# A change to a kernel

A Trainium2 kernel in raw Bass. Each change is traced through the code before it is run; then its result is given, and at the end why.

## The inputs

From the reference program:

~~~python
D_MODEL = 2048
BATCH = 1
SEQ = 256
DEPTH = 1
DEC_BATCH = 8
DEC_SEQ = 8
PAST_LEN = 2048
PAGE_SIZE = 128
MIX_WIDTH = D_MODEL
POOL_WIDTH = MIX_WIDTH // 2
POOL_WINDOWS = (2, 4, 8, 16)
POOL_GROUPS = len(POOL_WINDOWS)
POOL_GROUP_DIM = POOL_WIDTH // POOL_GROUPS
POOL_CACHE = max(POOL_WINDOWS) - 1
HG_WIDTH = MIX_WIDTH - POOL_WIDTH
HG_HEAD_DIM = 128
HG_HEADS = HG_WIDTH // HG_HEAD_DIM
CHUNK = 16
D_FF = ((8 * D_MODEL // 3 + 255) // 256) * 256
IN_COLS = POOL_WIDTH + 4 * HG_WIDTH
EPS = 1e-6
kernel_name = "hybrid_pool_hgrn2_decode_step"
_drawn_inputs = setup_inputs
def setup_inputs(seed: int = 0) -> dict:
    key = jax.random.key(seed)
    ks = jax.random.split(key, 20)
    nrm = lambda k, s, sc: jax.random.normal(k, s, jnp.float32) * sc
    return {
        "x_prompt": nrm(ks[0], (BATCH, SEQ, D_MODEL), 1.0),
        "x_sample": nrm(ks[1], (DEC_BATCH, DEC_SEQ, D_MODEL), 1.0),
        "cache_pool": nrm(ks[2], (DEPTH, DEC_BATCH, POOL_CACHE, POOL_WIDTH), 1.0),
        "state_hgrn": nrm(ks[3], (DEPTH, DEC_BATCH, HG_HEADS, HG_HEAD_DIM, HG_HEAD_DIM), 0.3),
        "lb_param": nrm(ks[4], (DEPTH + 1, HG_WIDTH), 0.1),
        "norm1": 1.0 + nrm(ks[5], (DEPTH, D_MODEL), 0.02),
        "w_in": nrm(ks[6], (DEPTH, D_MODEL, IN_COLS), D_MODEL ** -0.5),
        "w_pool": nrm(ks[7], (DEPTH, POOL_GROUPS, POOL_GROUP_DIM, POOL_GROUP_DIM), POOL_GROUP_DIM ** -0.5),
        "pool_scale": 1.0 + nrm(ks[8], (DEPTH, POOL_WIDTH), 0.02),
        "hg_norm": 1.0 + nrm(ks[9], (DEPTH, HG_WIDTH), 0.02),
        "w_o": nrm(ks[10], (DEPTH, MIX_WIDTH, D_MODEL), MIX_WIDTH ** -0.5),
        "norm2": 1.0 + nrm(ks[11], (DEPTH, D_MODEL), 0.02),
        "w_gate": nrm(ks[12], (DEPTH, D_MODEL, D_FF), D_MODEL ** -0.5),
        "w_up": nrm(ks[13], (DEPTH, D_MODEL, D_FF), D_MODEL ** -0.5),
        "w_down": nrm(ks[14], (DEPTH, D_FF, D_MODEL), D_FF ** -0.5),
        "norm_f": 1.0 + nrm(ks[15], (D_MODEL,), 0.02),
    }
def setup_inputs(seed=0):
    import zlib
    import numpy as np
    out = dict(_drawn_inputs(seed))
    spreads = {}
    factors = {'pool_scale': 5.481, 'hg_norm': 7.692, 'norm2': 4.665, 'norm_f': 2.739}
    for name, (base, spread) in spreads.items():
        noise = np.random.default_rng([zlib.crc32(name.encode()), seed]).standard_normal(out[name].shape)
        drawn = base * np.exp(spread * noise) if base else spread * noise
        out[name] = __import__('jax').numpy.asarray(drawn.astype(out[name].dtype))
    for name, factor in factors.items():
        out[name] = (out[name] * factor).astype(out[name].dtype)
    return out
~~~

## The kernel

This version passes the check below. Parts that the changes do not touch are left out, as marked.

~~~python
from contextlib import ExitStack
import concourse.bass as bass
from concourse import mybir
F32 = mybir.dt.float32
F32R = mybir.dt.float32r
BF16 = mybir.dt.bfloat16
U32 = mybir.dt.uint32
ALU = mybir.AluOpType
ACT = mybir.ActivationFunctionType
MUL, ADD, SUB = ALU.mult, ALU.add, ALU.subtract
P = 128
D = 2048
KD = D // P
HD = D // 2
TP, NB, TS = 256, 8, 8
NS = NB * TS
HB, HS = NB // 2, NS // 2
N = TP + NS
CH = 128
NC = TP // CH
PW = 1024
WINDOWS = (2, 4, 8, 16)
NG = len(WINDOWS)
GC = PW // NG
CACHE = max(WINDOWS) - 1
HEADS = 8
FF = 5632
KF = FF // P
BLOCKS = 4
KB = KF // BLOCKS
# ... lines 31 to 40 left out
C_END = C_IC + NG * 16
# ... lines 42 to 44 left out
QSTEP = 32
F0 = O0 + KD
PER_BLOCK = 2 * KB + KD
PUTS = LP + LS + 2
def constant_table(np):
# ... lines 50 to 61 left out
    for b in range(HB):
        for copy in range(3):
            c[copy * HS + b * TS:copy * HS + (b + 1) * TS, C_BM + b] = 1
    for g, w in enumerate(WINDOWS):
        c[:, C_IC + 16 * g:C_IC + 16 * g + 16] = 1 / np.minimum(np.arange(16) + 1, w).astype(np.float32)
    return c
def hybrid_kernel(nc, cache_pool, state_hgrn, w_in, w_pool, w_o, w_gate, w_up, w_down,
# ... lines 69 to 75 left out
    with ctx:
# ... lines 77 to 83 left out
        def sem(name):
            return ctx.enter_context(nc.semaphore(name))
# ... lines 86 to 106 left out
        wp, cache_t, st_new = passing([
            ("wp", [P, NG, 2, GC], F32), ("cache_t", [NB * CACHE, PW], F32), ("st", [NS + CACHE, PW], F32)])
# ... lines 109 to 131 left out
                ("po_hi", N), ("po_lo", N), ("wp_hi", GC), ("wp_lo", GC))])
        late = ExitStack()
        vv, = region(late, [("vv", [P, N], F32)])
        tm, qm = region(late, [("tm", [P, 3, P], F32), ("qm", [P, NB * QSTEP], F32)])
        vt, kt = region(late, [("vt", [P, 3, P], F32), ("kt", [P, 2, P], F32)])
        sc, scs = region(late, [("sc", [P, NC, CH], F32), ("scs", [P, P], F32)])
        s0, sn = region(late, [("s0", [P, NB, P], F32), ("sn", [P, NB, P], F32)])
        k3, v3 = region(late, [("k3", [P, 2, P], F32R), ("v3", [3 * HS, 2, P], F32R)])
        vm, = region(late, [("vm", [P, 2, HB, P], F32R)])
        s1, s2, dg = region(late, [("s1", [P, P], F32), ("s2", [P, P], F32), ("dg", [P, N], F32)])
        late.close()
        early.close()
        bank = [ctx.enter_context(nc.psum_tensor(f"bank{i}", [P, 512], F32)) for i in range(8)]
        zb, (SA, SB, SC, TV, TK, OT) = bank[:2], bank[2:]
        ident = cst[:, C_ID:C_ID + P]
        def pcol(name, i):
            at = 0
            for n, r in PARAMS:
                if n == name:
                    return par[:, bass.ds(i + at, 1)]
                at += r
        CHUNKS = ((0, 2), (2, 4), (4, 6), (6, 8), (8, 10), (10, 12), (12, 14), (14, 16))
        BEHIND = (1, 3, 5, 7, 9, 11, 13)
        raw_loaded = [sem("raw_loaded0"), sem("raw_loaded1")]
        hi_ready, lo_ready, piece_used, unit_read = (sem(n) for n in ("hi_ready", "lo_ready", "piece_used", "unit_read"))
        ident_loaded, masks_loaded, par_loaded, wp_loaded, cache_loaded, s0_loaded = (
            sem(n) for n in ("ident_loaded", "masks_loaded", "par_loaded", "wp_loaded",
                             "cache_loaded", "s0_loaded"))
        x_loaded = [sem(f"x_loaded{chunk}") for chunk in range(len(CHUNKS))]
        w_first = [sem(f"w_first{chunk}") for chunk in range(len(CHUNKS))]
        w2_loaded = [sem("w2_loaded0"), sem("w2_loaded1")]
        first_hi, first_lo, w3_loaded = (sem(n) for n in ("first_hi", "first_lo", "w3_loaded"))
        fill_done, lb_max, lb_exp, lb_ready = (
            sem(n) for n in ("fill_done", "lb_max", "lb_exp", "lb_ready"))
        dve_link, newton_step = sem("dve_link"), sem("newton_step")
# ... lines 167 to 174 stand in the diff
        zf_tanh, f_ready, prod_ready, q_ready, qr_ready, qm_ready, kx_ready, km_ready = (
            sem(n) for n in ("zf_tanh", "f_ready", "prod_ready", "q_ready", "qr_ready", "qm_ready", "kx_ready",
                             "km_ready"))
        v_tr, k_tr, vt_ready, kt_ready, vm_ready, sc_mm, sc_put, put_go = (
            sem(n) for n in ("v_tr", "k_tr", "vt_ready", "kt_ready", "vm_ready", "sc_mm", "sc_put", "put_go"))
        v3_hi, v3_lo, k3_lo = (sem(n) for n in ("v3_hi", "v3_lo", "k3_lo"))
        st_mm, s1_ready, s2_ready, s2_stored, sdec_ready, sn_mm, sn_ready, sn_stored = (
            sem(n) for n in ("st_mm", "s1_ready", "s2_ready", "s2_stored", "sdec_ready", "sn_mm", "sn_ready", "sn_stored"))
        o_mm, o_squared, o_std, o_rec, o_scaled, o_back = (
            sem(n) for n in ("o_mm", "o_squared", "o_std", "o_rec", "o_scaled", "o_back"))
        g_act, gated, gm_hi, gm_lo, oss_fill, qm_zero = (
            sem(n) for n in ("g_act", "gated", "gm_hi", "gm_lo", "oss_fill", "qm_zero"))
        x1_sq, x1_acc, h2_hi, h2_lo = (sem(n) for n in ("x1_sq", "x1_acc", "h2_hi", "h2_lo"))
        ffn_mean, gate_act, hid_ready, hid_hi, hid_lo = (
            sem(n) for n in ("ffn_mean", "gate_act", "hid_ready", "hid_hi", "hid_lo"))
        yg_ready, x2_sq, x2_acc, last_sq, y_mean, y_scaled, y_diag, y_spread = (
            sem(n) for n in ("yg_ready", "x2_sq", "x2_acc", "last_sq", "y_mean", "y_scaled", "y_diag", "y_spread"))
        block = ctx.enter_context(nc.Block())
        def after(eng, semaphore, value):
            if not isinstance(value, int) or value > 0:
                eng.wait_ge(semaphore, value)
        HALF = ((0, 8), (8, 16))
        def first_raw(chunk):
            both = raw[:, :, :].rearrange("p s x -> p (s x)")[:, 2 * CHUNKS[chunk][0] * P:2 * CHUNKS[chunk][1] * P]
            return both.rearrange("p (k u c) -> p k u c", u=2, c=P)
        def side_by_side(w, chunk):
            return w[:, :, CHUNKS[chunk][0] * P:CHUNKS[chunk][1] * P].rearrange("p u (k c) -> p k u c", c=P)
        HALF_D = ((0, 8), (8, KB))
        Y_TOKENS = (0, P, N - P)
        Y_PIECES = ((0, 2), (2, 4), (4, 7), (7, 10), (10, 13), (13, 16))
        def blocks_of(ap, level, n):
            return ap[:, 0:n].rearrange("p (m a j) -> p m a j", a=2, j=2 ** level)
        def times(level, n, lo, t0=0):
            m, m0 = n // 2 ** (level + 1), t0 // 2 ** (level + 1)
            return tl[level][:, m0:m0 + m, lo:lo + 2].unsqueeze(3).to_broadcast([P, m, 2, 2 ** level])
# ... lines 210 to 216 left out
        def spaced(ap):
            return ap.rearrange("p (g t) -> p g t", t=HS)[:, :, 0:2 * TS]
# ... lines 219 to 225 left out
        def facing(ap, level, j):
            size = 2 ** (level + 1)
            return bass.AP(ap.tensor, ap.offset + HS * j + 2 ** level,
                           [ap.ap[0], [CH + HS * (CH // HS - 1 - 2 * j), NC], [size, HS // size], [1, 2 ** level]])
        def facing_out(ap, level, j):
            return bass.AP(ap.tensor, ap.offset + HS // 2 * j,
                           [ap.ap[0], [(CH + HS * (CH // HS - 1 - 2 * j)) // 2, NC], [2 ** level, HS // 2 ** (level + 1)],
# ... lines 233 to 250 left out
        def _(sp):
# ... lines 252 to 265 left out
            for p, tiles in enumerate(HALF):
# ... lines 267 to 277 left out
            with sp.Fori(0, HEADS) as h:
                for j, part in enumerate((2, 1, 3, 4)):
                    load(H0 + 4 * h + j, j % 2, win_v, (0, KD), part * PW + h * P)
# ... lines 281 to 283 left out
            with sp.Fori(0, BLOCKS) as b:
                with sp.Fori(0, KB) as j:
                    for k, view in enumerate((wg_v, wu_v)):
# ... lines 287 to 295 left out
        def _(pe):
            def unit(n, par_, rhs, halves=HALF, between=(None, None), tile_wait=None,
# ... lines 298 to 300 left out
                for p, (k0, k1) in enumerate(halves):
# ... lines 302 to 353 left out
            def cache_tiles(g):
                pe.wait_ge(ident_loaded, 16)
                pe.wait_ge(cache_loaded, 16)
                after(pe, cache_in, g)
# ... lines 358 to 361 left out
                last.then_inc(cache_tr, 1)
            def pool_states(g):
                pe.wait_ge(tails_ready, g + 1)
# ... lines 365 to 367 left out
                last.then_inc(st_tr, 1)
            def pool_product(g):
                pe.wait_ge(po_hi_s, 2 * g + 2)
                pe.wait_ge(po_lo_s, 2 * g + 2)
                for ct, bk in enumerate((SA, SB)):
                    if g >= 1:
                        pe.wait_ge(mp_lo_s, 2 * (g - 1) + ct + 1)
# ... lines 375 to 403 left out
            def rec_scores(r, n):
# ... lines 405 to 409 left out
                pe.wait_ge(mp_lo_s, HEADS)
# ... lines 411 to 414 left out
                def level(bk, at, l):
                    for j in range(CH // HS):
                        keys_of = km[l][:, HS * j:HS * (j + 1)]
                        rows = bk[HS * j:HS * (j + 1), at:at + P]
# ... lines 419 to 432 left out
                for c in range(NC):
                    for j in range(CH // HS):
                        t0 = c * CH + HS * (CH // HS - 1 - j if c else j)
                        pe.matmul(SA[HS * j:HS * (j + 1), t0:t0 + HS], kx0[:, c * CH + HS * j:c * CH + HS * (j + 1)],
                                  zq[:, t0:t0 + HS], start=True, stop=True)
                for i in range(2):
                    t0 = TP + HS * i
                    pe.matmul(SA[HS * i:HS * (i + 1), t0:t0 + HS], ks[0][:, HS * i:HS * (i + 1)],
                              zq[:, t0:t0 + HS], start=True, stop=True)
                for l in range(LS):
                    for i in range(2):
                        t0, at = TP + HS * i, N + 32 * l + HS // 2 * i
                        last = pe.matmul(SA[HS * i:HS * (i + 1), at:at + HS // 2].rearrange("p (m j) -> p m j", j=2 ** l),
                                         ks[l][:, HS * i:HS * (i + 1)], right_half(qr[l][:, t0:t0 + HS], l),
# ... lines 447 to 455 left out
            def rec_s0(r):
# ... lines 457 to 459 left out
                for i in range(2):
                    for j in range(NB // 2):
                        b = 2 * j + i
                        at = QSTEP * b - TS * i
                        last = pe.matmul(out[j * HS:(j + 1) * HS, :], qm[:, at:at + HS], s0[:, b, :], start=False,
                                         stop=(i == 1))
                last.then_inc(o_mm, 1)
            def rec_state(r):
# ... lines 468 to 470 left out
                for c in range(NC):
                    last = pe.matmul(SC[:, c * P:(c + 1) * P], kt[:, c, :], vt[:, c, :], start=True, stop=True)
                last.then_inc(st_mm, 1)
            def rec_out(r):
# ... lines 475 to 477 left out
                pe.matmul(OT[:, 0:P], sc[:, 0, :], vt[:, 0, :], start=True, stop=True)
                pe.matmul(OT[:, P:TP], sc[:, 1, :], vt[:, 1, :], start=True, stop=False)
                pe.matmul(OT[:, P:TP], qr[LP][:, CH:TP], s1[:, :], start=False, stop=True)
                pe.matmul(OT[:, TP:TP + P], scs[:, :], vt[:, 2, :], start=True, stop=False)
# ... lines 482 to 484 left out
                for i, bk in enumerate((SA, SB)):
                    last = pe.matmul(bk[:, :].rearrange("p (b v) -> p b v", v=P), k3[:, i, :], vm[:, i, :, :],
# ... lines 487 to 493 left out
            def first_head_mid():
                pool_states(NG - 1)
                pool_product(2)
            unit(H0, 0, a_rhs, between=(first_head_mid, None))
            unit(H0 + 1, 1, a_rhs)
            unit(H0 + 2, 0, a_rhs, between=(lambda: pool_product(NG - 1), None))
            def scored_late(n, par_, r):
                unit(n, par_, a_rhs, between=(None, lambda: rec_scores(r, n)))
            def state_and_out(n, par_, r):
                unit(n, par_, a_rhs, between=(lambda: rec_state(r), lambda: rec_out(r)))
            def turned_early(n, par_, r):
                unit(n, par_, a_rhs, between=(lambda: rec_back(r), None))
            scored_late(H0 + 3, 1, 0)
            with pe.Fori(0, HEADS - 1) as i:
                state_and_out(H0 + 4 * i + 4, 0, i)
                unit(H0 + 4 * i + 5, 1, a_rhs)
                turned_early(H0 + 4 * i + 6, 0, i)
                scored_late(H0 + 4 * i + 7, 1, i + 1)
            def part_of(j, k0, k1, used=0):
                for k in range(k0, k1):
                    if k % 8 == 0:
                        pe.wait_ge(hi_ready, 2 * (O0 + j) + k // 8 - 3)
                        pe.wait_ge(lo_ready, 2 * (O0 + j) + k // 8 - 3)
                    r_hi, r_lo = m_rhs(k)
                    cols = slice(k * P, (k + 1) * P)
                    out = zb[j][:, 0:N]
                    pe.matmul(out, whi[:, j, cols], r_hi, start=(k == 0), stop=False)
                    pe.matmul(out, whi[:, j, cols], r_lo, start=False, stop=False)
                    last = pe.matmul(out, wlo[:, j, cols], r_hi, start=False, stop=(k == KD - 1))
                if used:
                    last.then_inc(piece_used, used)
            own = KD - 1
            pe.wait_ge(unit_read, O0 - 1)
            pe.wait_ge(mp_lo_s, HEADS)
            pe.wait_ge(gm_hi, HEADS - 1)
            pe.wait_ge(gm_lo, HEADS - 1)
            part_of(0, 0, 8, used=1)
            rec_state(HEADS - 1)
# ... lines 532 to 544 stand in the diff
            def a2_tile(k):
                pe.wait_ge(h2_hi, k + 1)
                pe.wait_ge(h2_lo, k + 1)
            def rms_second():
                pe.wait_ge(x1_acc, KD)
                pe.matmul(TV[:, 0:N], ones[:, :], acc[:, :], start=True, stop=True).then_inc(stat_mm, 1)
            def ffn(b, first, final):
                n0 = F0 + PER_BLOCK * b
                if first:
                    unit(n0, 0, a_rhs, between=(rms_second, None), tile_wait=a2_tile)
                    unit(n0 + 1, 1, a_rhs)
                with pe.Fori(1 if first else 0, KB) as j:
                    unit(n0 + 2 * j, 0, a_rhs)
                    unit(n0 + 2 * j + 1, 1, a_rhs)
                nd = n0 + 2 * KB
                def h_tile(k):
                    pe.wait_ge(hid_hi, KB * b + k + 1)
                    pe.wait_ge(hid_lo, KB * b + k + 1)
                unit(nd, 0, h_rhs, HALF_D, tile_wait=h_tile)
                unit(nd + 1, 1, h_rhs, HALF_D)
                with pe.Fori(1, KD // 2 - 1 if final else KD // 2) as j:
                    for k in range(2):
                        unit(nd + 2 * j + k, k, h_rhs, HALF_D)
                if final:
                    def square_columns(squares, first):
                        for c, t0 in enumerate(Y_TOKENS):
                            last = pe.matmul(TV[:, 0:3], squares[:, t0:t0 + P], pick[:, 2 - c:5 - c],
                                             start=first and c == 0, stop=not first and c == 2)
                        return last
                    def early_sum():
                        pe.wait_ge(x2_acc, KD - 1)
                        square_columns(acc, True)
                    unit(nd + KD - 2, 0, h_rhs, HALF_D)
                    unit(nd + KD - 1, 1, h_rhs, HALF_D, between=(None, early_sum))
                    pe.wait_ge(last_sq, 1)
                    square_columns(sq, False).then_inc(stat_mm, 1)
# ... lines 581 to 587 left out
        def _(act):
            def split_hi(n, par_, halves=HALF):
                act.wait_ge(raw_loaded[par_], 8 * (n - par_) - 16)
                for p, tiles in enumerate(halves):
                    hi_piece(n, par_, p, tiles)
# ... lines 593 to 605 left out
            def cache_copy(g):
                act.wait_ge(cache_tr, g + 1)
                after(act, pooled_ready, g - 1)
                act.wait_ge(pad_zero, 1)
# ... lines 610 to 613 left out
                last.then_inc(cache_in, 1)
# ... lines 615 to 638 left out
            split_hi(U0 + 4, 0)
# ... lines 640 to 643 left out
            def tail_copy(g):
                act.wait_ge(unit_read, U0 + 2 * g + 2)
                act.wait_ge(cache_in, g + 1)
                after(act, st_tr, g)
# ... lines 648 to 653 left out
                last.then_inc(tails_ready, 1)
            def state_copy(g):
                act.wait_ge(st_tr, g + 1)
                act.activation(st_new[:, g * TP:(g + 1) * TP], TK[0:NS + CACHE, 0:TP], ACT.Copy).then_inc(st_copied, 1)
            def pool_split(g):
                act.wait_ge(wp_loaded, 16)
                after(act, pool_mm, 2 * g)
                act.activation(wp_hi[:, :, :], wp[:, g, :, :], ACT.Copy).then_inc(po_hi_s, 1)
                act.wait_ge(pooled_ready, g + 1)
                act.activation(po_hi[:, :, :], pooled[:, :, :], ACT.Copy).then_inc(po_hi_s, 1)
            def pool_hi(g):
                for ct, bk in enumerate((SA, SB)):
# ... lines 666 to 669 left out
            split_hi(U0 + 5, 1)
# ... lines 671 to 676 left out
            split_hi(U0 + 6, 0)
# ... lines 678 to 687 left out
            split_hi(U0 + 8, 0)
# ... lines 689 to 705 left out
            def sample_rows(t3, bk, copies):
                for copy in copies:
                    for i in range(2):
                        last = act.activation(t3[copy * HS:(copy + 1) * HS, i, :], bk[i * HS:(i + 1) * HS, TP:TP + P],
                                              ACT.Copy)
                return last
            def rec_tokens(r):
# ... lines 713 to 715 left out
                sample_rows(k3, TK, (0, 2)).then_inc(kt_ready, 1)
                act.wait_ge(v_tr, r + 1)
                act.activation(vt[:, 0:2, :], TV[:, 0:TP].rearrange("p (c v) -> p c v", c=2), ACT.Copy)
                act.activation(vt[0:NS, 2, :], TV[0:NS, TP:TP + P], ACT.Copy).then_inc(vt_ready, 1)
# ... lines 720 to 750 left out
            def rec_stores(r):
                act.wait_ge(s2_ready, r + 1)
                act.dma_start(hgrn_prompt[0, 0, bass.ds(r, 1), :, :].rearrange("o k v -> k (o v)"), s2[:, :])\
                   .then_inc(s2_stored, 16)
                act.wait_ge(sn_ready, r + 1)
                act.dma_start(hgrn_sample[0, :, bass.ds(r, 1), :, :].rearrange("b o k v -> k (b o) v"), sn[:, :, :])\
                   .then_inc(sn_stored, 16)
            def gate_split(h):
                act.wait_ge(gated, h + 1)
                act.activation(bh_hi[:, h, :], ga[:, :], ACT.Copy).then_inc(gm_hi, 1)
            def turn(n, h, r):
                rec_tokens(r)
                silu_g(r, n - 1)
                decayed(r)
                split_hi(n + 1, 1)
                forget(h, n)
                split_hi(n + 2, 0)
                rec_squares(r)
                load_s0(h)
                rec_stores(r)
                rec_scale(r)
                silu_q(h, n + 1)
                split_hi(n + 3, 1)
                gate_split(r)
            split_hi(H0 + 1, 1)
            tail_copy(NG - 1)
            state_copy(NG - 1)
            act.wait_ge(st_copied, NG)
            act.dma_start(pool_sample[0, :, CACHE - TS:CACHE, :], st_new[0:NS, :]).then_inc(out_done, 16)
            act.dma_start(pool_prompt[0, 0], st_new[NS:NS + CACHE, :]).then_inc(out_done, 16)
            act.wait_ge(t_ones, 1)
            act.activation(warm[:, 0:1], epst[:, 0:1], ACT.Silu)
            pool_hi(2)
            forget(0, H0)
            split_hi(H0 + 2, 0)
            pool_split(NG - 1)
# ... lines 787 to 793 stand in the diff
            with act.Fori(0, HEADS - 1) as i:
                turn(H0 + 4 * i + 4, i + 1, i)
                split_hi(H0 + 4 * i + 8, 0)
            rec_tokens(HEADS - 1)
            silu_g(HEADS - 1, O0 - 1)
            decayed(HEADS - 1)
            split_hi(O0 + 1, 1)
            act.activation(warm[:, 0:1], epst[:, 0:1], ACT.Sqrt)
            rec_squares(HEADS - 1, silu_next=False)
            act.wait_ge(raw_loaded[0], 8 * (O0 + 2) - 16)
            hi_piece(O0 + 2, 0, 0, HALF[0])
            rec_scale(HEADS - 1)
            rec_stores(HEADS - 1)
            gate_split(HEADS - 1)
            hi_piece(O0 + 2, 0, 1, HALF[1])
            def h2_part(j):
                act.wait_ge(unit_read, O0 + j + 1)
                act.activation(a_hi[:, j, :], x1[:, j, :], ACT.Copy, scale=pcol("norm2", j)).then_inc(h2_hi, 1)
            h2_part(0)
            h2_part(1)
            with act.Fori(1, KD // 2) as i:
                for k in range(2):
                    split_hi(O0 + 1 + 2 * i + k, 1 - k)
                    h2_part(2 * i + k)
            def silu(n):
                act.wait_ge(unit_read, n + 1)
                act.activation(sg[:, :], zg[:, :], ACT.Silu).then_inc(gate_act, 1)
            def hidden_hi(c, j):
                act.wait_ge(hid_ready, c + 1)
                act.activation(h_hi[:, j, :], hid[:, :], ACT.Copy).then_inc(hid_hi, 1)
            def ffn(b, first, final):
                n0 = F0 + PER_BLOCK * b
                def pair(j, halves):
                    split_hi(n0 + 2 * j + 1, 1)
                    silu(n0 + 2 * j)
                    split_hi(n0 + 2 * j + 2, 0, halves)
                    hidden_hi(KB * b + j, j)
                if first:
                    split_hi(n0 + 1, 1)
                    act.wait_ge(stat_mm, 1)
                    act.activation(sg[:, :], TV[:, 0:N], ACT.Sqrt, bias=epst[:, 0:1], scale=1.0 / D).then_inc(rms_std, 1)
                    act.activation(hid[:, :], TV[:, 0:N], ACT.Identity, bias=epst[:, 0:1], scale=1.0 / D)\
                       .then_inc(ffn_mean, 1)
                    silu(n0)
                    split_hi(n0 + 2, 0)
                    hidden_hi(0, 0)
                with act.Fori(1 if first else 0, KB - 1) as j:
                    pair(j, HALF)
                pair(KB - 1, HALF_D)
                nd = n0 + 2 * KB
                def y_part(j):
                    act.wait_ge(unit_read, nd + j + 1)
                    act.activation(yg[:, j, :], x1[:, j, :], ACT.Copy, scale=pcol("norm_f", j)).then_inc(yg_ready, 1)
                if not final:
                    with act.Fori(0, KD // 2 - 1) as j:
                        split_hi(nd + 2 * j + 1, 1, HALF_D)
                        split_hi(nd + 2 * j + 2, 0, HALF_D)
                    split_hi(nd + KD - 1, 1, HALF_D)
                    split_hi(nd + KD, 0)
                else:
# ... lines 854 to 869 stand in the diff
                    act.activation(ystat[:, 0, :], TV[:, 0:3], ACT.Sqrt, bias=epst[:, 0:1]).then_inc(rms_std, 1)
                    act.activation(ystat[:, 1, :], TV[:, 0:3], ACT.Identity, bias=epst[:, 0:1]).then_inc(y_mean, 1)
            ffn(0, True, False)
            with act.Fori(1, BLOCKS - 1) as b:
                ffn(b, False, False)
            ffn(BLOCKS - 1, False, True)
            store_turned(act, 1)
        @block.vector
        def _(dve):
            links = [0]
            def link(ins):
                links[0] += 1
                ins.then_inc(dve_link, 1)
                dve.wait_ge(dve_link, links[0])
            def split_lo(n, par_, halves=HALF):
                for p, tiles in enumerate(halves):
                    lo_piece(n, par_, p, tiles)
            def lo_piece(n, par_, p, tiles):
                dve.wait_ge(hi_ready, 2 * n + p - 3)
                cols = slice(tiles[0] * P, tiles[1] * P)
                dve.tensor_tensor(wlo[:, par_, cols], raw[:, par_, cols], whi[:, par_, cols].bitcast(F32), SUB)\
                   .then_inc(lo_ready, 1)
            def done(n):
                dve.wait_ge(piece_used, 2 * n + 2)
            def scaled(n, par_, out):
                done(n)
                return dve.tensor_tensor(out, zb[par_][:, 0:N], rbc[:, :], MUL)
            def turned(n, par_):
                done(n)
                z = zb[par_]
                dve.tensor_tensor(vv[:, 0:CH], z[:, 0:CH], rbc[:, 0:CH], MUL)
                dve.tensor_tensor(second_turned(vv), z[:, CH:TP], rbc[:, CH:TP], MUL)
                return dve.tensor_tensor(vv[:, TP:N], z[:, TP:N], rbc[:, TP:N], MUL)
            def split_rest(out_lo, src, out_hi):
                return dve.tensor_tensor(out_lo, src, out_hi.bitcast(F32), SUB)
            dve.memset(ones[:, :], 1.0).then_inc(fill_done, 1)
# ... lines 906 to 967 left out
            dve.wait_ge(pad_zero, 1)
            def u_part(ft):
# ... lines 970 to 974 left out
                after(dve, pooled_ready, g - 1)
                after(dve, tails_ready, g - 1)
# ... lines 977 to 982 left out
            def pool_means(g):
                win = (wa, wb, wa, wb)[g]
                inv = 1.0 / WINDOWS[g]
                dve.wait_ge(win_ready, g + 1)
                after(dve, po_hi_s, 2 * g)
                after(dve, po_lo_s, 2 * g)
                dve.tensor_tensor(pooled[:, :, 0:16], win[:, :, CACHE:CACHE + 16],
                                  cst[:, C_IC + 16 * g:C_IC + 16 * g + 16].unsqueeze(1).to_broadcast([P, 2, 16]),
                                  MUL).then_inc(fix_ready, 1)
# ... lines 992 to 998 left out
                dve.wait_ge(fix_ready, g + 1)
                dve.tensor_tensor(pooled[:, :, 0:16], pooled[:, :, 0:16], uu[:, g % 2, :, CACHE:CACHE + 16], SUB)\
                   .then_inc(pooled_ready, 1)
            def pool_split(g):
                dve.wait_ge(po_hi_s, 2 * g + 1)
                dve.tensor_tensor(wp_lo[:, :, :], wp[:, g, :, :], wp_hi[:, :, :].bitcast(F32), SUB).then_inc(po_lo_s, 1)
                dve.wait_ge(po_hi_s, 2 * g + 2)
                split_rest(po_lo[:, :, :], pooled[:, :, :], po_hi[:, :, :]).then_inc(po_lo_s, 1)
            def pool_lo(g):
                for ct, bk in enumerate((SA, SB)):
                    j = 2 * g + ct
                    dve.wait_ge(mp_hi_s, j + 1)
                    dve.scalar_tensor_tensor(out=bp_lo[:, j, :], in0=bk[:, 0:N], scalar=pcol("pool_scale", j),
                                             in1=bp_hi[:, j, :].bitcast(F32), op0=MUL, op1=SUB).then_inc(mp_lo_s, 1)
# ... lines 1013 to 1047 left out
            def queries(h):
# ... lines 1049 to 1053 left out
                for l in range(LP):
                    n = N if l < LS - 1 else TP
                    dve.wait_ge(qr_ready, (LP + 1) * h + l + 1)
                    if l == LS - 1:
                        dve.tensor_tensor(qm[:, :].rearrange("p (b t) -> p b t", t=QSTEP)[:, :, 0:TS]
# ... lines 1059 to 1065 left out
            def rec_scores(r):
# ... lines 1067 to 1072 left out
                def put_level(bk, at_, l):
                    put(right_half(sc[:, :, :].rearrange("p c t -> p (c t)"), l), mask(C_MP + l * P, P, l),
# ... lines 1075 to 1080 left out
                put(sc[:, :, :], cst[:, C_ID:C_ID + NC * P].bitcast(U32).rearrange("p (c t) -> p c t", c=NC),
                    SA[:, 0:TP].rearrange("p (c t) -> p c t", c=NC))
                put(spaced(scs[0:NS, :]), ident[0:NS, 0:NS].bitcast(U32).rearrange("p (g t) -> p g t", t=2 * TS),
                    SA[0:NS, TP:N].rearrange("p (g t) -> p g t", t=2 * TS))
                for l in range(LS):
                    at = C_MS + 32 * l
                    put(spaced_half(scs[0:NS, :], l), grouped(cst[0:NS, at:at + 32].bitcast(U32), l),
# ... lines 1088 to 1091 left out
            def rec_sample_lo(r):
                for copy, t3, bk, ready, signal in ((2, v3, TV, v3_hi, v3_lo), (1, k3, TK, kt_ready, k3_lo)):
                    dve.wait_ge(ready, r + 1)
                    for i in range(2):
                        last = split_rest(t3[copy * HS:(copy + 1) * HS, i, :], bk[i * HS:(i + 1) * HS, TP:TP + P],
                                          t3[0:HS, i, :])
# ... lines 1098 to 1105 left out
            def rec_sample_state(r):
                dve.wait_ge(sn_mm, r + 1)
                dve.wait_ge(sdec_ready, r + 1)
                for i, bk in enumerate((SA, SB)):
                    part = sn[:, 4 * i:4 * i + 4, :]
                    last = dve.tensor_tensor(part, part, bk[:, :].rearrange("p (b v) -> p b v", v=P), ADD)
# ... lines 1112 to 1121 left out
            def rec_gate(r, src):
# ... lines 1123 to 1126 left out
                own = ga[:, TP:N].rearrange("p (g t) -> p g t", t=2 * TS)
                dve.scalar_tensor_tensor(out=own, in0=samples, scalar=pcol("hg_norm", r), in1=own,
                                         op0=MUL, op1=MUL).then_inc(gated, 1)
            def gate_lo(r):
                dve.wait_ge(gm_hi, r + 1)
                split_rest(bh_lo[:, r, :], ga[:, :], bh_hi[:, r, :]).then_inc(gm_lo, 1)
            def values(n, par_):
                done(n)
                turned(n, par_).then_inc(unit_read, 1)
            def turn(n, h, r):
                scaled(n - 1, 1, zf[:, :]).then_inc(unit_read, 1)
                rec_scores(r)
                rec_sample_lo(r)
                rec_state(r)
                split_lo(n + 1, 1)
                dve.wait_ge(g_act, r + 1)
                scaled(n, 0, zf[:, :]).then_inc(unit_read, 1)
                rec_sample_state(r)
                products(h)
                split_lo(n + 2, 0)
                rec_newton(r)
                scaled(n + 1, 1, zq[:, :]).then_inc(unit_read, 1)
                split_lo(n + 3, 1)
                queries(h)
                dve.wait_ge(o_back, r + 1)
                rec_gate(r, turned_bank())
                gate_lo(r)
                values(n + 2, 0)
            split_lo(H0 + 1, 1)
            pool_lo(2)
            scaled(H0, 0, zf[:, :]).then_inc(unit_read, 1)
            split_lo(H0 + 2, 0)
            pool_means(NG - 1)
            pool_split(NG - 1)
            dve.wait_ge(t_ones, 1)
            products(0)
            scaled(H0 + 1, 1, zq[:, :]).then_inc(unit_read, 1)
            split_lo(H0 + 3, 1)
# ... lines 1165 to 1180 stand in the diff
            scaled(O0 - 1, 1, zf[:, :]).then_inc(unit_read, 1)
            rec_scores(HEADS - 1)
            rec_sample_lo(HEADS - 1)
            rec_state(HEADS - 1)
            split_lo(O0 + 1, 1)
            rec_newton(HEADS - 1)
            rec_sample_state(HEADS - 1)
            lo_piece(O0 + 2, 0, 0, HALF[0])
            dve.wait_ge(o_back, HEADS)
            rec_gate(HEADS - 1, turned_bank())
            gate_lo(HEADS - 1)
            def mixed_sum(j, k):
                done(O0 + j)
                dve.tensor_tensor(x1[:, j, :], x1[:, j, :], zb[k][:, 0:N], ADD).then_inc(unit_read, 1)
            def mixed_lo(j):
                dve.wait_ge(h2_hi, j + 1)
                dve.scalar_tensor_tensor(out=a_lo[:, j, :], in0=x1[:, j, :], scalar=pcol("norm2", j),
                                         in1=a_hi[:, j, :].bitcast(F32), op0=MUL, op1=SUB).then_inc(h2_lo, 1)
            mixed_sum(0, 0)
            lo_piece(O0 + 2, 0, 1, HALF[1])
            mixed_sum(1, 1)
            mixed_lo(0)
            mixed_lo(1)
            with dve.Fori(1, KD // 2) as i:
                for k in range(2):
                    split_lo(O0 + 1 + 2 * i + k, 1 - k)
                    mixed_sum(2 * i + k, k)
                    mixed_lo(2 * i + k)
            def ffn(b, first, final):
                n0 = F0 + PER_BLOCK * b
                def up(n, c, j):
                    scaled(n, 1, zu[:, :]).then_inc(unit_read, 1)
                    dve.wait_ge(unit_read, n + 1)
                    dve.wait_ge(gate_act, c + 1)
                    dve.tensor_tensor(hid[:, :], zu[:, :], sg[:, :], MUL).then_inc(hid_ready, 1)
# ... lines 1216 to 1236 left out
                pair(KB - 1, HALF_D)
                nd = n0 + 2 * KB
                def down(j, par_):
                    done(nd + j)
                    dve.tensor_tensor(x1[:, j, :], x1[:, j, :], zb[par_][:, 0:N], ADD).then_inc(unit_read, 1)
                def down_pair(j):
                    split_lo(nd + 2 * j + 1, 1, HALF_D)
                    down(2 * j, 0)
                    split_lo(nd + 2 * j + 2, 0, HALF_D)
# ... lines 1246 to 1248 left out
                split_lo(nd + KD - 1, 1, HALF_D)
                down(KD - 2, 0)
                if not final:
                    split_lo(nd + KD, 0)
# ... lines 1253 to 1275 left out
        def _(pool):
            for q in range(2):
                last = pool.memset(uu[:, q, :, 0:CACHE], 0.0)
            last.then_inc(pad_zero, 1)
# ... lines 1280 to 1282 left out
            last.then_inc(t_ones, 1)
            steps = 0
            for g, w in enumerate(WINDOWS):
                pool.wait_ge(unit_read, U0 + 2 * g + 2)
                pool.wait_ge(cache_in, g + 1)
                after(pool, pooled_ready, g)
                src, dst, spare, first = uu[:, g % 2], wa, wb, 1
                span = 1
                while span < w:
# ... lines 1292 to 1294 left out
                    if span < w:
                        ins.then_inc(win_step, 1)
                        steps += 1
                        pool.wait_ge(win_step, steps)
                    else:
                        ins.then_inc(win_ready, 1)
                    src, dst, spare, first = dst, spare, dst, first + span
            def rec_sample(r):
                pool.wait_ge(v3_lo, r + 1)
                after(pool, sn_mm, r)
                shape = [3 * HS, HB, P]
                for i in range(2):
                    last = pool.tensor_tensor(vm[0:3 * HS, i, :, :], v3[:, i:i + 1, :].bitcast(F32).to_broadcast(shape),
                                              cst[0:3 * HS, C_BM:C_BM + HB].unsqueeze(2).to_broadcast(shape), MUL)
                last.then_inc(vm_ready, 1)
            def keys(h):
                pool.wait_ge(f_ready, h + 1)
                after(pool, sc_mm, 3 * h)
                after(pool, k_tr, h)
                spans = [(lambda ap: ap[:, 0:CH], 0, CH, 0), (second_turned, CH, CH, 1)]
                for part, t0, n in [s[:3] for s in spans] + [(lambda ap: ap[:, TP:N], TP, NS)]:
                    last = pool.tensor_tensor(part(kx0).rearrange("p (m a) -> p m a", a=2),
                                              ones[:, 0:1].unsqueeze(2).to_broadcast([P, n // 2, 2]),
                                              tl[0][:, t0 // 2:(t0 + n) // 2, 1:3], SUB)
                last.then_inc(kx_ready, 1)
                for l in range(LP):
                    src, m = (kp if l else kx0), CH // 2 ** (l + 1)
                    one = ones[:, 0:1].unsqueeze(2).unsqueeze(3).to_broadcast([P, NC, m, 2 ** l])
                    pool.wait_ge(kx_ready, (LP + 1) * h + l + 1)
                    pool.tensor_tensor(km[l][:, :].rearrange("p (m a j) -> p a m j", a=2, j=2 ** l),
                                       left_halves(src[:, :], l), one, MUL).then_inc(km_ready, 1)
                    if l:
                        pool.wait_ge(prod_ready, LP * h + l)
                        pool.wait_ge(km_ready, LP * h + l + 1)
                    for part, t0, n, c in spans:
                        if l:
                            firsts = half_of(part(kp), l, 0)
                            last = pool.tensor_tensor(firsts, firsts,
                                                      tl[l][:, c * m:(c + 1) * m, 2:3].to_broadcast([P, m, 2 ** l]), MUL)
                        else:
                            last = pool.tensor_tensor(blocks_of(part(kp), 0, CH), blocks_of(part(kx0), 0, CH),
                                                      times(0, CH, 2, t0), MUL)
                    if l < LS:
                        last = pool.tensor_tensor(blocks_of(ks[l + 1], l, NS), blocks_of(ks[l], l, NS),
                                                  times(l, NS, 2, TP), MUL)
                    last.then_inc(kx_ready, 1)
# ... lines 1341 to 1346 stand in the diff
                rec_sample(h)
            pool.wait_ge(gm_lo, HEADS)
            pool.memset(acc[:, :], 0.0).then_inc(acc_zero, 1)
            pool.wait_ge(acc_zero, 1)
            with pool.Fori(0, KD) as j:
                pool.wait_ge(unit_read, O0 + j + 1)
                pool.tensor_tensor(sq[:, :], x1[:, j, :], x1[:, j, :], MUL).then_inc(x1_sq, 1)
                pool.wait_ge(x1_sq, j + 1)
                pool.tensor_tensor(acc[:, :], acc[:, :], sq[:, :], ADD).then_inc(x1_acc, 1)
                pool.wait_ge(x1_acc, j + 1)
            pool.wait_ge(stat_mm, 1)
            pool.memset(acc[:, :], 0.0).then_inc(acc_zero, 1)
            pool.wait_ge(acc_zero, 2)
            nd = F0 + PER_BLOCK * (BLOCKS - 1) + 2 * KB
            def x2_squares(j):
                pool.wait_ge(unit_read, nd + j + 1)
                pool.tensor_tensor(sq[:, :], x1[:, j, :], x1[:, j, :], MUL).then_inc(x2_sq, 1)
                pool.wait_ge(x2_sq, j + 1)
                pool.tensor_tensor(acc[:, :], acc[:, :], sq[:, :], ADD).then_inc(x2_acc, 1)
                pool.wait_ge(x2_acc, j + 1)
            with pool.Fori(0, KD // 2 - 1) as i:
                for k in range(2):
                    x2_squares(2 * i + k)
            x2_squares(KD - 2)
INS = ["cache_pool", "state_hgrn", "w_in", "w_pool", "w_o", "w_gate", "w_up", "w_down"]
OUTS = [(P, KD, N), (1, 1, CACHE, PW), (1, 1, HEADS, P, P), (1, NB, CACHE, PW), (1, NB, HEADS, P, P)]
def kernel(**inputs):
    import numpy as np
    import concourse.bacc as bacc
    from concourse.bass_utils import run_bass_kernel_spmd as run
    nc = bacc.Bacc("TRN2", target_bir_lowering=False, num_devices=1)
    arrays = {f"in_{name}": np.ascontiguousarray(inputs[name]) for name in INS}
    arrays["in_consts"] = constant_table(np)
    tokens = np.concatenate([inputs["x_prompt"].reshape(TP, D), inputs["x_sample"].reshape(NS, D)])
    arrays["in_x_turned"] = np.ascontiguousarray(tokens.T.reshape(KD, P, N).transpose(1, 0, 2))
    first_two = inputs["w_in"][0][:, 0:2 * P].reshape(KD, P, 2 * P)
# ... lines 1383 to 1388 left out
    args += [nc.dram_tensor(f"out_{i}", s, F32, kind="ExternalOutput").ap() for i, s in enumerate(OUTS)]
# ... lines 1390 to 1394 left out
~~~

## The check

Each version is built for the chip and then run in the instruction-level simulator with its race detector on. The run must end, and the outputs must be finite and agree with the reference within bounds. A version can fail by a data race, a semaphore race, a deadlock, NaN or inf, wrong values, a read of memory that it has not written, or a refusal by the build. The simulator fills memory that was never written with NaN and refuses most reads of bytes that still belong to an earlier tile.

## Change 1, to the kernel above

~~~diff
--- before.py
+++ after.py
@@ -167,8 +167,8 @@
         xsq_act, xsq_dve, first_kept, rms_sum, rms_mean, rms_std, stat_mm = (
             sem(n) for n in ("xsq_act", "xsq_dve", "first_kept", "rms_sum", "rms_mean", "rms_std", "stat_mm"))
         ahi_ready, alo_ready = (sem(n) for n in ("ahi_ready", "alo_ready"))
-        t_ones, tails_ready, sc_zero, acc_zero, pad_zero, cache_tr, cache_in, win_step, win_ready, fix_ready, pooled_ready, po_hi_s, po_lo_s = (
-            sem(n) for n in ("t_ones", "tails_ready", "sc_zero", "acc_zero", "pad_zero", "cache_tr", "cache_in", "win_step", "win_ready", "fix_ready",
+        t_ones, tails_ready, sc_zero, qm_clear, acc_zero, pad_zero, cache_tr, cache_in, win_step, win_ready, fix_ready, pooled_ready, po_hi_s, po_lo_s = (
+            sem(n) for n in ("t_ones", "tails_ready", "sc_zero", "qm_clear", "acc_zero", "pad_zero", "cache_tr", "cache_in", "win_step", "win_ready", "fix_ready",
                              "pooled_ready", "po_hi_s", "po_lo_s"))
         pool_mm, mp_hi_s, mp_lo_s, st_tr, st_copied, out_done = (
             sem(n) for n in ("pool_mm", "mp_hi_s", "mp_lo_s", "st_tr", "st_copied", "out_done"))
@@ -532,13 +532,13 @@
             part_of(0, 8, own)
             rec_out(HEADS - 1)
             pe.wait_ge(unit_read, O0)
-            part_of(1, 0, 10)
+            part_of(1, 0, 7)
             rec_back(HEADS - 1)
-            part_of(1, 10, own)
+            part_of(1, 7, 13)
             pe.wait_ge(gm_hi, HEADS)
             pe.wait_ge(gm_lo, HEADS)
             part_of(0, own, KD, used=1)
-            part_of(1, own, KD, used=2)
+            part_of(1, 13, KD, used=2)
             with pe.Fori(1, KD // 2) as i:
                 for k in range(2):
                     unit(O0 + 2 * i + k, k, m_rhs)
@@ -787,7 +787,7 @@
             silu_q(0, H0 + 1)
             split_hi(H0 + 3, 1)
             pool_hi(NG - 1)
-            act.wait_ge(sc_zero, 1)
+            act.wait_ge(sc_zero, 5)
             act.dma_start(s0[:, :, :], state_hgrn[0, :, 0, :, :].rearrange("b k v -> k b v")).then_inc(s0_loaded, 16)
             split_hi(H0 + 4, 0)
             act.wait_ge(out_done, 48)
@@ -854,16 +854,16 @@
                     act.wait_ge(s2_stored, 16 * HEADS)
                     act.wait_ge(sn_stored, 16 * HEADS)
                     split_hi(nd + 1, 1, HALF_D)
+                    split_hi(nd + 2, 0, HALF_D)
                     y_part(0)
                     act.activation(warm[:, 1:2], epst[:, 0:1], ACT.Sqrt)
-                    split_hi(nd + 2, 0, HALF_D)
-                    y_part(1)
                     with act.Fori(1, KD // 2 - 1) as j:
                         split_hi(nd + 2 * j + 1, 1, HALF_D)
+                        y_part(2 * j - 1)
+                        split_hi(nd + 2 * j + 2, 0, HALF_D)
                         y_part(2 * j)
-                        split_hi(nd + 2 * j + 2, 0, HALF_D)
-                        y_part(2 * j + 1)
                     split_hi(nd + KD - 1, 1, HALF_D)
+                    y_part(KD - 3)
                     y_part(KD - 2)
                     y_part(KD - 1)
                     act.wait_ge(stat_mm, 2)
@@ -1165,16 +1165,12 @@
             pool_lo(NG - 1)
             dve.wait_ge(st_tr, NG)
             dve.wait_ge(pool_mm, 2 * NG)
-            dve.memset(sc[:, :, :], 0.0)
-            dve.memset(qm[:, :], 0.0)
-            dve.memset(vt[:, 2, :], 0.0)
-            dve.memset(k3[3 * HS:P, :, :].bitcast(F32), 0.0)
-            dve.memset(vm[3 * HS:P, :, :, :].bitcast(F32), 0.0)
-            dve.memset(scs[:, :], 0.0).then_inc(sc_zero, 1)
-            dve.wait_ge(sc_zero, 1)
+            dve.memset(qm[:, :], 0.0).then_inc(qm_clear, 1)
+            dve.wait_ge(qm_clear, 1)
             queries(0)
             values(H0 + 2, 0)
             split_lo(H0 + 4, 0)
+            dve.wait_ge(sc_zero, 5)
             with dve.Fori(0, HEADS - 1) as i:
                 turn(H0 + 4 * i + 4, i + 1, i)
                 split_lo(H0 + 4 * i + 8, 0)
@@ -1341,6 +1337,12 @@
             pool.wait_ge(fill_done, 3)
             pool.wait_ge(masks_loaded, 16)
             keys(0)
+            pool.wait_ge(st_tr, NG)
+            pool.wait_ge(mp_lo_s, HEADS)
+            for n, part in enumerate((vt[:, 2, :], k3[3 * HS:P, :, :].bitcast(F32), sc[:, :, :], scs[:, :],
+                                      vm[3 * HS:P, :, :, :].bitcast(F32))):
+                pool.memset(part, 0.0).then_inc(sc_zero, 1)
+                pool.wait_ge(sc_zero, n + 1)
             rec_sample(0)
             with pool.Fori(1, HEADS) as h:
                 keys(h)
~~~

### Trace

1. The diff, hunk by hunk.
- Hunk 1: a new semaphore `qm_clear`.
- Hunk 2: PE, `part_of(1, ...)` is split at 7 and 13 instead of 10 and `own` = 15; touches `zb[1]`, `hi_ready`, `lo_ready`, `gm_hi`, `gm_lo`, `piece_used`.
- Hunk 3: ACT waits `sc_zero` 5 instead of 1 before the DMA into `s0`.
- Hunk 4: ACT, final block; `y_part` calls are moved one `split_hi` later; touches `unit_read`, `yg_ready`, `whi`, `yg`.
- Hunk 5: DVE keeps only the `qm` memset, now signalled by `qm_clear`; `dve.wait_ge(sc_zero, 5)` stands before the head loop.
- Hunk 6: Pool clears `vt[:, 2, :]`, `k3[96:128]`, `sc`, `scs`, `vm[96:128]` after `st_tr` 4 and `mp_lo_s` 8, one `sc_zero` increment each.

2. Hunk 2. Is every k of unit 1 covered once? The ranges are 0..6, 7..12, 13..15: sixteen tiles, `start` at k = 0, `stop` at k = 15. The `k % 8 == 0` waits fire at k = 0 in the first call and at k = 8 in the second. The k = 8 wait, value `2 * (O0 + 1) - 2`, now comes after `rec_back(7)` instead of before. ACT issues `split_hi(O0 + 1, 1)` and DVE `split_lo(O0 + 1, 1)` before `rec_scale(7)` and `rec_newton(7)`, so neither depends on `rec_back`; no cycle forms. Tiles 13 and 14 move behind `gm_hi`, `gm_lo` 8, a stronger wait. `used=2` remains on the last matmul. The Trainium skill, TensorE: Matmul & The Clock Gate, states that matmuls complete in program order, so `piece_used` counts as before.

3. Hunk 4. Coverage of `y_part`: 0 first; the loop runs j = 1..6 and gives 1, 2 at j = 1, 5, 6 at j = 3, 11, 12 at j = 6; then 13, 14, 15. All sixteen run in ascending order, so `yg_ready` value m still means tiles 0..m-1. The `split_hi` order is nd+1, nd+2, nd+3 ... nd+14, nd+15, unchanged. Can `split_hi(nd + 2)` before `y_part(0)` block? The body of `hi_piece` is left out. The non-final branch issues `split_hi(nd + 2j + 1)` and `split_hi(nd + 2j + 2)` with no `y_part` at all, so a split cannot need one. `y_part(j)` only waits `unit_read` nd+j+1, reads `x1[:, j, :]` and writes `yg`. The `unit_read` wait was on the ACT queue ahead of the split; the printed `split_hi` carries its own `raw_loaded` wait, and `y_part` touches none of `whi`. Nothing printed is lost here.

4. Hunk 6, legality. All five targets are SBUF tiles; the `k3` and `vm` slices start at partition 96 with 32 partitions and are written as F32 through `bitcast`. No PSUM operand reaches Pool. Each memset is followed by `pool.wait_ge(sc_zero, n + 1)`, so the increments 1..5 are ordered, and waiters on ACT and DVE use the final value 5. Only Pool increments `sc_zero`. The wait after the fifth memset also orders `vm[96:128]` before the writes of `rec_sample(0)` to `vm[0:96]`.

5. Hunk 6, deadlock. `mp_lo_s` 8 comes from DVE `pool_lo(3)`, which needs `mp_hi_s` from ACT `pool_hi(3)`, which stands before `act.wait_ge(sc_zero, 5)`, and PE `pool_product(3)` inside unit H0+2. `st_tr` 4 comes in `first_head_mid`. Pool first runs `keys(0)`, waiting `f_ready` 1 and `prod_ready` up to LP-1; `forget(0, H0)` and `products(0)` both precede those points. So `sc_zero` reaches 5 without any blocked producer. PE `rec_scores(0)` in unit H0+3 needs keys and `queries(0)`; `queries(0)` no longer needs `sc_zero`. Does DVE pass `split_lo(H0 + 4, 0)` before its new wait? It needs ACT `split_hi(H0 + 4, 0)`, after ACT's `sc_zero` 5, already free. The chain ends.

6. Hunk 6, write-after-read on aliased bytes. The `late` regions reuse bytes of earlier tiles; the layout lines are left out. The old memsets on DVE followed `st_tr` 4, `pool_mm` 8 and DVE program order after `pool_lo(3)`. Pool waits `st_tr` 4 and `mp_lo_s` 8. `mp_lo_s` 8 follows `mp_hi_s` 8, which follows the last pool product, so reads of `po_hi`, `po_lo`, `wp_hi`, `wp_lo` by PE are done. DVE `pool_split(3)` reads `pooled`, `po_hi`, `wp_hi`; its `po_lo_s` 8 gates `pool_product(3)`, so it lies inside the chain. `pool_means(3)` reads `wb` and `uu`; `pooled_ready` 4 gates ACT `pool_split(3)`, then `po_hi_s` 8, then the product. `tail_copy(3)` precedes `st_tr` 4 through `tails_ready`. Pool's own window steps end in `win_ready`, awaited by `pool_means`. Every earlier access that the old DVE waits covered is covered by these two waits.

7. Hunk 5, readers of the cleared tiles. `sc` and `scs` are written by DVE `put` in `rec_scores(r)`, first in `turn(..., 0)`, after `dve.wait_ge(sc_zero, 5)`. `vt[0:NS, 2, :]` and `k3` rows are written by ACT `rec_tokens(0)`, inside the loop after `act.wait_ge(sc_zero, 5)`; DVE `rec_sample_lo` writes `k3[32:64]` after its own wait. PE reads `sc`, `scs`, `vt[:, 2, :]` in `rec_out(0)` and `k3`, `vm` in the sample matmuls; their waits are left out, but they must follow DVE and ACT writers that follow value 5, and `vm_ready` from Pool. `values(H0 + 2, 0)` writes `vv`, a separate region, not cleared by Pool.

8. Hunk 5, `qm`. The memset keeps the waits `st_tr` 4 and `pool_mm` 8, then `qm_clear` 1 orders it before `queries(0)` writes `qm`. The Trainium skill, VectorE: DVE Perf Modes, warns that back-to-back DVE operations are not fenced without a semaphore; the wait supplies it. `qm_clear` has one increment and one waiter. An older name `qm_zero` exists; it is a distinct semaphore.

9. Hunk 3, the `s0` load. Formerly `sc_zero` 1 implied the DVE waits and the `qm` memset. Value 5 now implies `st_tr` 4 and `mp_lo_s` 8, which by step 6 cover the same earlier tiles. `s0` and `qm` are separate `late` regions. Does PE's read of `qm` in `rec_s0` lean on `sc_zero`? It follows `queries`, signalled through `qm_ready`, which follows the `qm_clear` wait. Did ACT rely on `sc_zero` 1 for DVE progress up to `pool_lo(3)`? `mp_lo_s` 8 carries that too.

10. Weighing. No printed line gives a race, a cycle or a missing tile. The riskiest new access is the Pool memset over bytes once held by the pooling tiles; `pool.wait_ge(mp_lo_s, HEADS)` with `pool.wait_ge(st_tr, NG)` closes it, and `dve.wait_ge(sc_zero, 5)` closes the later writes to `sc` and `scs`. A remaining risk is a data race through aliasing in the lines left out. The forecast is a pass.

Verdict before the run: it passes the check (chance of passing: 80 in 100).

### Result

The version passed the check. It also gave the right result on a Trainium2 chip.

## Why change 1 passed

A near version failed with a data race:

~~~text
RaceCondition: Serialization hazard (Pool instruction with Q7 core 6 writing SBUF partitions 96-111 then Pool instruction with Q7 core 0 writing SBUF partitions 96-111): the earlier instruction is Pool instruction #53 and engine Pool is only synchronized with Pool instructions through #50 when the current instruction issues; two Q7 cores both reading, or both writing, the same 16 SBUF partitions at the same time can corrupt data and hang the Pool engine (seen on trn2 hardware). Make the Pool engine wait for the earlier instruction's completion before it issues the current one.
Earlier instruction:
[cut]
~~~

From that version to this one:

~~~diff
--- before.py
+++ after.py
@@ -788,5 +788,5 @@
             split_hi(H0 + 3, 1)
             pool_hi(NG - 1)
-            act.wait_ge(sc_zero, 1)
+            act.wait_ge(sc_zero, 5)
             act.dma_start(s0[:, :, :], state_hgrn[0, :, 0, :, :].rearrange("b k v -> k b v")).then_inc(s0_loaded, 16)
             split_hi(H0 + 4, 0)
@@ -1171,5 +1171,5 @@
             values(H0 + 2, 0)
             split_lo(H0 + 4, 0)
-            dve.wait_ge(sc_zero, 1)
+            dve.wait_ge(sc_zero, 5)
             with dve.Fori(0, HEADS - 1) as i:
                 turn(H0 + 4 * i + 4, i + 1, i)
@@ -1340,9 +1340,8 @@
             pool.wait_ge(st_tr, NG)
             pool.wait_ge(mp_lo_s, HEADS)
-            pool.memset(vt[:, 2, :], 0.0)
-            pool.memset(k3[3 * HS:P, :, :].bitcast(F32), 0.0)
-            pool.memset(sc[:, :, :], 0.0)
-            pool.memset(scs[:, :], 0.0)
-            pool.memset(vm[3 * HS:P, :, :, :].bitcast(F32), 0.0).then_inc(sc_zero, 1)
+            for n, part in enumerate((vt[:, 2, :], k3[3 * HS:P, :, :].bitcast(F32), sc[:, :, :], scs[:, :],
+                                      vm[3 * HS:P, :, :, :].bitcast(F32))):
+                pool.memset(part, 0.0).then_inc(sc_zero, 1)
+                pool.wait_ge(sc_zero, n + 1)
             rec_sample(0)
             with pool.Fori(1, HEADS) as h:
~~~

The most fragile place is the new run of five Pool memsets, where the start partition changes between neighbours. `vt[:, 2, :]`, `sc` and `scs` start at partition 0; `k3[3 * HS:P]` and `vm[3 * HS:P]` start at 96, since `HS` is 32. The rule comes from the message: two Q7 cores writing the same 16 partitions at once can corrupt data and hang the Pool engine. Cores are counted from the operand's start partition, so partitions 96-111 fall to core 6 in a memset from 0 and to core 0 in a memset from 96, even when the tiles are different. The Trainium skill, GPSIMD Engine Reference, states that consecutive Pool instructions are no barrier between cores.

The near version issued all five back to back with one increment. Its pair, core 6 then core 0, is likely `vt[:, 2, :]` then `k3[3 * HS:P]`, the first such switch. This version follows each memset with `pool.wait_ge(sc_zero, n + 1)`, so each completes before the next issues, and the fifth wait separates the `vm` memset from `rec_sample(0)`. The ACT and DVE waits rise to 5 to match the five increments. In the earlier kernel these memsets ran on DVE, where no Q7 cores are involved.

The trace in hindsight. Step 4 decided it, for an incomplete reason: it quoted `pool.wait_ge(sc_zero, n + 1)` and the starts at partition 96, but read the waits as ordering increments, missing the two-core hazard on partitions 96-111 that they close. Step 10 therefore ranked aliasing as the riskiest access.

Step 2 is not false, only unproven in one clause: "now comes after `rec_back(7)` instead of before" is right, yet "neither depends on `rec_back`" rests on left-out bodies of `hi_piece` and `rec_back`; its numbers hold. Step 1 overstates hunk 4: only `y_part(0)` to `y_part(13)` move one `split_hi` later, while `y_part(KD - 2)` and `y_part(KD - 1)` follow `split_hi(nd + KD - 1, 1, HALF_D)` as before. Steps 3, 5, 6, 7 and 9 also leaned on left-out lines. The pass settles the aliasing doubt of steps 6 and 10 for the checker; the chip run gave the right result.

To carry over. When writes move to the Pool engine, compare the start partitions of neighbouring Pool instructions: where they differ and the partition ranges overlap, check for a wait on the earlier one's completion, even across different tiles. Then recount every waiter of that semaphore against the new number of increments.
